# A change to a kernel

A Trainium2 kernel in raw Bass. Each change is traced through the code before it is run; then its result is given, and at the end why.

## The inputs

From the reference program:

~~~python
D_MODEL = 1024
BATCH = 1
SEQ = 256
DEPTH = 1
NSA_HEADS = 8
NSA_KV_GROUPS = 2
NSA_HPG = NSA_HEADS // NSA_KV_GROUPS
NSA_HEAD_DIM = 64
CMP_BLOCK = 32
CMP_STRIDE = 16
CMP_HIDDEN = 256
SLC_BLOCK = 64
SLC_TOPK = 16
WINDOW = 512
Q_BLOCK = 128
GDN_HEADS = 4
GDN_HEAD_DIM = 128
GDN_CONV = 4
GDN_CHUNK = 64
N_EXPERTS = 32
TOP_K = 4
D_EXPERT = 1024
SWIGLU_LIMIT = 7.0
SWIGLU_ALPHA = 1.702
MOE_ROW_BLOCK = 256
EPS = 1e-6
NEG = -1e30
NSA_WIDTH = NSA_HEADS * NSA_HEAD_DIM
NSA_KV_WIDTH = NSA_KV_GROUPS * NSA_HEAD_DIM
GDN_WIDTH = GDN_HEADS * GDN_HEAD_DIM
MIX_WIDTH = NSA_WIDTH + GDN_WIDTH
IN_SPLITS = (NSA_WIDTH, NSA_KV_WIDTH, NSA_KV_WIDTH, NSA_KV_WIDTH, NSA_KV_WIDTH, NSA_KV_WIDTH,
             NSA_KV_WIDTH, 3 * NSA_HEADS, 3 * GDN_WIDTH, GDN_WIDTH, GDN_HEADS, GDN_HEADS)
IN_WIDTH = sum(IN_SPLITS)
kernel_name = 'hybrid_nsa_gdn_moe_block'
~~~

The reference program's inputs, by name, type and shape:

~~~text
x: float32 [1, 256, 1024]
attn_norm_g: float32 [1, 1024]
w_in: float32 [1, 1024, 3360]
nsa_q_norm_g: float32 [1, 64]
nsa_kc_norm_g: float32 [1, 64]
nsa_ks_norm_g: float32 [1, 64]
nsa_kw_norm_g: float32 [1, 64]
cmp_k_pos: float32 [1, 32, 64]
cmp_k_w1: float32 [1, 2048, 256]
cmp_k_b1: float32 [1, 256]
cmp_k_w2: float32 [1, 256, 64]
cmp_k_b2: float32 [1, 64]
cmp_v_pos: float32 [1, 32, 64]
cmp_v_w1: float32 [1, 2048, 256]
cmp_v_b1: float32 [1, 256]
cmp_v_w2: float32 [1, 256, 64]
cmp_v_b2: float32 [1, 64]
nsa_out_norm_g: float32 [1, 512]
gdn_conv_w: float32 [1, 4, 1536]
gdn_a_log: float32 [1, 4]
gdn_dt_bias: float32 [1, 4]
gdn_out_norm_g: float32 [1, 128]
w_out: float32 [1, 1024, 1024]
ffn_norm_g: float32 [1, 1024]
router_w: float32 [1, 1024, 32]
router_b: float32 [1, 32]
exp_w_gate: float32 [1, 32, 1024, 1024]
exp_b_gate: float32 [1, 32, 1024]
exp_w_up: float32 [1, 32, 1024, 1024]
exp_b_up: float32 [1, 32, 1024]
exp_w_down: float32 [1, 32, 1024, 1024]
exp_b_down: float32 [1, 32, 1024]
~~~

## The kernel

This version passes the check below. Parts that the changes do not touch are left out, as marked.

~~~python
from contextlib import ExitStack
import concourse.bass as bass
from concourse import mybir
F32 = mybir.dt.float32
I32 = mybir.dt.int32
ACT = mybir.ActivationFunctionType
ALU = mybir.AluOpType
AX = mybir.AxisListType
P = 128
SEQ = 256
D = 1024
T2 = SEQ // P
# ... lines 13 to 16 left out
NE = 32
# ... lines 18 to 20 left out
SLOTS = 10
PAIRS = NE // 2
BODY = 5
LAPS = 6
SINGLY = 24
TURNS = (PAIRS - 1) // BODY
CHUNKS = 12
# ... lines 28 to 30 left out
C_ID = 0
# ... lines 32 to 51 left out
B_AL = B_RB + NE
# ... lines 53 to 60 left out
LAST_USER = {("qkv", 1): "q0", ("qkv", 3): "q1", ("qkv", 5): "q2", ("uc", 1): "c", ("ub", 1): "b", ("ua", 1): "a",
# ... lines 62 to 67 left out
assert len(EXPERT_RING) == SLOTS and CHUNKS * BODY == SLOTS * LAPS and 1 + BODY * TURNS == PAIRS
def slab_plan():
    uses, landed, plan = [0] * SLOTS, [0] * SLOTS, {}
    for i, name in enumerate(SLABS):
        s = i % FRONT_SLOTS
        landed[s] += 16 * PIECES.get(name, 1)
        plan[name] = (s, landed[s], uses[s])
        uses[s] += 1
    for name, s in REGIONS.items():
        plan[name] = (s, 0, 0)
        uses[s] += 1
    return plan, uses, landed
# ... lines 80 to 118 left out
    used, plan, turn = [0] * 8, {}, 0
# ... lines 120 to 128 left out
def hybrid_block(nc, a, out):
    slab, front_uses, front_landed = slab_plan()
    bank = bank_plan()
# ... lines 132 to 137 left out
    with ctx:
# ... lines 139 to 141 left out
        def sem(name):
            if name not in sems:
                sems[name] = ctx.enter_context(nc.semaphore(name))
            return sems[name]
# ... lines 146 to 156 left out
        rw = tables[:, C_END + B_END:C_END + B_END + KC * NE]
        vnew_ = tables[:, C_ONE + 3072:]
        assert C_END + B_END + KC * NE <= C_ONE + 3072
# ... lines 160 to 177 left out
        ident = marks[:, C_ID:C_ID + P]
# ... lines 179 to 256 left out
        posm = stat(2 * (NE + 1)).rearrange("p (t n) -> p t n", t=T2)
        gates = stat(2 * (NE + 1)).rearrange("p (t n) -> p t n", t=T2)
# ... lines 259 to 263 left out
        m_hT = [nsa[:, 512:1024], nsa[:, 1024:1536]]
        m_g = nsa[:, 1536:2048]
        m_sg = nsa[:, 2048:2560]
        m_gs = m_g
        m_uc = nsa[:, 2560:3072]
        m_act = m_sg
        m_aT = nsa[:, 3072:3584]
# ... lines 271 to 275 left out
        m_gT = nsa[0:NE, 5504:5760].rearrange("p (t n) -> p t n", t=T2)
        ps = [ctx.enter_context(nc.psum_tensor(f"bank{b}", [P, 512], F32)) for b in range(8)]
        bG, bU, bA, bT1, bT2, bD, bS0, bS1 = ps
        scatter_bank = ((bS0, bT2), (bS1, bT1))
# ... lines 280 to 283 left out
        def ringv(s):
            return late[s] if s in late else ring[:, PLACE[s] * 4096:(PLACE[s] + 1) * 4096]
        def pairv(s):
            return nsa[:, 6144:] if s in late else ring[:, PLACE[s] * 4096:(PLACE[s] + 2) * 4096]
        def signal_of(job):
            if job in LAST_USER:
                s, _, uses = slab[LAST_USER[job]]
                return freed[s], uses + 1
            b = bank[job][0]
            return bank_full[b], fulls[job]
        def full(eng, job):
            eng.wait_ge(*signal_of(job))
            return ps[bank[job][0]]
        def read(ins, job):
            ins.then_inc(bank_read[bank[job][0]], 1)
        def copied(eng, job):
            b, n = bank[job]
            eng.wait_ge(bank_read[b], n + 1)
        def chunk(r, turn, j):
            k = j % SLOTS
            s = EXPERT_RING[k]
            lap = r * ((6 * NE + SLOTS - 1 - k) // SLOTS) + turn * LAPS + j // SLOTS
            return s, lap + front_uses[s], lap * 16 + (front_landed[s] + 16)
        def second_half(j):
            k = j % SLOTS
            s = EXPERT_RING[k]
            n = j // SLOTS + 1 if j < SINGLY else len([i for i in range(SINGLY) if i % SLOTS == k]) + 1
            return front_landed[s] + 16 * n
# ... lines 312 to 317 stand in the diff
            return ap.rearrange("p a b -> p (a b)")
        w_in = a["w_in"][0]
        wi = w_in.rearrange("(c p) n -> p c n", p=P)
        w_out = a["w_out"][0]
        wexp = [a[n][0].rearrange("e (p h c) f -> e h p (c f)", h=2, p=P)
                for n in ("exp_w_gate", "exp_w_up", "exp_w_down")]
        whole = [a[n][0].rearrange("e (p r) f -> e p (r f)", p=P) for n in ("exp_w_gate", "exp_w_up", "exp_w_down")]
        def rows_of_runs(v):
            return v.rearrange("p (q h c) -> p h c q", h=2, c=4)
        def place_of_runs(v):
            return v.rearrange("p (h c q) -> p h c q", h=2, c=4)
        block = ctx.enter_context(nc.Block())
        @block.sync
        def _(sp):
            cols = {"q0": 1304, "q1": 1816, "q2": 2328, "b": 512, "a": 0, "z": 2840}
            def load(name):
                s, _, uses = slab[name]
                if uses > 0:
                    sp.wait_ge(freed[s], uses)
                dst = ringv(s)
                v = dst.rearrange("p (c n) -> p c n", c=KC)
                if name in cols:
                    sp.dma_start(v, wi[:, :, cols[name]:cols[name] + 512]).then_inc(landed[s], 16)
                elif name == "c":
                    sp.dma_start(v[:, :, 0:280], wi[:, :, 1024:1304]).then_inc(landed[s], 16)
                    sp.dma_start(v[:, :, 280:288], wi[:, :, 3352:3360]).then_inc(landed[s], 16)
                elif name in ("w1k", "w1v"):
                    src = a["cmp_k_w1" if name == "w1k" else "cmp_v_w1"][0]
                    sp.dma_start(dst.rearrange("p (j n) -> p j n", j=16),
                                 src.rearrange("(j p) n -> p j n", p=P)).then_inc(landed[s], 16)
                elif name == "wo_gdn":
                    sp.dma_start(dst.rearrange("p (k n) -> p k n", k=4),
                                 w_out[512:1024, :].rearrange("(k p) n -> p k n", p=P)).then_inc(landed[s], 16)
                else:
                    v = w_out[0:512, :].rearrange("(g k d) n -> g d k n", g=2, k=4)
                    for g in range(2):
                        sp.dma_start(dst[64 * g:64 * g + 64, :].rearrange("p (k n) -> p k n", k=4),
                                     v[g]).then_inc(landed[s], 16)
            def row(lo, n, name, signal, part=(0, P), table=bc):
                sp.dma_start(table[part[0]:part[0] + part[1], lo:lo + n],
                             a[name][0].partition_broadcast(part[1])).then_inc(sem(signal), 16)
            xi = a["x"][0].rearrange("(t p) d -> t p d", p=P)
            sp.dma_start(xt[:, 0, :], xi[0]).then_inc(sem("x0_landed"), 16)
            sp.dma_start(gain, a["attn_norm_g"][0].partition_broadcast(P)).then_inc(sem("gain_landed"), 16)
            sp.dma_start(xt[:, 1, :], xi[1]).then_inc(sem("x1_landed"), 16)
            sp.dma_start(marks[:, :], a["const_table"][:, 0:C_ONE]).then_inc(sem("ident_landed"), 16)
# ... lines 364 to 367 left out
            sp.dma_start(cst[:, C_ONE:], a["const_table"][:, C_ONE:]).then_inc(sem("const_landed"), 16)
            sp.dma_start(vec[V_CONV:V_CONV + 48, :],
                         a["gdn_conv_w"][0].rearrange("j (m p) -> (j m) p", p=P)).then_inc(sem("vec_landed"), 16)
            sp.dma_start(vec[V_OUTG:V_OUTG + 4, :].rearrange("k (g d) -> k g d", g=2),
                         a["nsa_out_norm_g"][0].rearrange("(g k d) -> k g d", g=2, k=4)).then_inc(sem("vec_landed"), 16)
            for v, nm in enumerate(("cmp_k_pos", "cmp_v_pos")):
                sp.dma_start(vec[V_POS + 16 * v:V_POS + 16 * v + 16, :].rearrange("j (i d) -> j i d", i=2),
                             a[nm][0].rearrange("(j i) d -> j i d", i=2)).then_inc(sem("vec_landed"), 16)
            sp.dma_start(vec[V_FG:V_FG + 8, :],
# ... lines 377 to 385 left out
            row(B_RB, NE, "router_b", "late_rows")
            row(B_B1, 256, "cmp_k_b1", "late_rows", part=(0, 64), table=bcc)
            row(B_B1, 256, "cmp_v_b1", "late_rows", part=(64, 64), table=bcc)
            row(B_B2, DH, "cmp_k_b2", "late_rows", table=bcc)
            row(B_B2 + DH, DH, "cmp_v_b2", "late_rows", table=bcc)
            for v, nm in enumerate(("cmp_k_w2", "cmp_v_w2")):
                sp.dma_start(w2[:, 2 * v * DH:2 * (v + 1) * DH].rearrange("p (j n) -> p j n", j=2),
                             a[nm][0].rearrange("(j p) n -> p j n", p=P)).then_inc(sem("w2_landed"), 16)
            sp.dma_start(rw[:, :].rearrange("p (c n) -> p c n", c=KC),
                         a["router_w"][0].rearrange("(c p) n -> p c n", p=P)).then_inc(sem("rw_landed"), 16)
            for i, nm in enumerate(("exp_b_down", "exp_b_gate", "exp_b_up")):
                sp.dma_start(btab[NE * i:NE * (i + 1), :], a[nm][0]).then_inc(sem("btab_landed"), 16)
            for name in SLABS[5:]:
                load(name)
            full(sp, ("hidT",))
            sp.dma_start(gain2, a["ffn_norm_g"][0].partition_broadcast(P)).then_inc(sem("gain2_landed"), 16)
            def halves(r, turn, lo, hi):
                for j in range(lo, hi):
                    s, uses, _ = chunk(r, turn, j)
                    sp.wait_ge(freed[s], uses)
                    sp.dma_start(ringv(s), wexp[j % 6 // 2][turn * (2 * BODY) + j // 6, j % 2]).then_inc(landed[s], 16)
            def chunks(r, turn, lo, hi):
                for j in range(lo, hi, 2):
                    s, uses, _ = chunk(r, turn, j + 1)
# ... lines 410 to 428 stand in the diff
                    sp.wait_ge(sem("added"), 4 * (PAIRS - 1) + 2 * hf + t + 1)
                    sp.dma_start(oo[t][:, 512 * hf:512 * hf + 512], xt[:, t, 512 * hf:512 * hf + 512])\
                        .then_inc(sem("out_written"), 16)
            sp.wait_ge(sem("counts_ready"), 1)
            most = sp.value_load(cnt_i[0:1, 0:1], min_val=0, max_val=SEQ)
            with sp.Fori(1, ROUNDS) as r:
                with sp.If(most > r * CAP):
                    chunks(r, 0, 0, CHUNKS)
                    with sp.Fori(0, TURNS) as turn:
                        chunks(r, turn, CHUNKS, CHUNKS * (BODY + 1))
                    sp.wait_ge(sem("added"), (r + 1) * (4 * PAIRS))
                    sp.wait_ge(sem("out_written"), (r + 3) * 16)
                    sp.dma_start(out[0].rearrange("(t p) d -> p t d", p=P), xt).then_inc(sem("out_written"), 16)
            sp.wait_ge(sem("out_written"), 4 * 16)
        @block.tensor
        def _(pe):
            order = iter(pe_front_order())
            def take(job):
                nxt = next(order)
                assert nxt == job, (nxt, job)
# ... lines 449 to 455 left out
            for t in range(T2):
                pe.wait_ge(sem("h_ready"), t + 1)
                for i in range(2):
                    o = take(("hT", t, i))
                    for c in range(4):
                        m = pe.transpose(o[:, c * P:(c + 1) * P], h[:, t, (4 * i + c) * P:(4 * i + c + 1) * P], ident)
                    done(m, ("hT", t, i))
            def natural(job, t, name, n):
                s, val, _ = slab[name]
                w = ringv(s).rearrange("p (c n) -> p c n", c=KC)
# ... lines 466 to 472 left out
            def qkv(i):
                s, val, _ = slab[f"q{i // 2}"]
                w = ringv(s).rearrange("p (c n) -> p c n", c=KC)
# ... lines 476 to 483 left out
            def turn4(job, cols):
                o = take(job)
                for hd in range(4):
                    m = pe.transpose(o[:, hd * P:(hd + 1) * P], cols(hd), ident)
                done(m, job)
            def heads(job, lhs, rhs):
                o = take(job)
                for hd in range(4):
                    n = len(lhs)
                    for i in range(n):
                        m = pe.matmul(o[:, hd * P:(hd + 1) * P], lhs[i][:, hd, :], rhs[i][:, hd, :],
# ... lines 495 to 500 left out
            done(pe.transpose(o[:, 0:V_END], vec[0:V_END, :], ident[0:V_END, 0:V_END]), ("vecT",))
# ... lines 502 to 518 left out
            def turn_nsa(t):
# ... lines 520 to 522 left out
                for b in range(2):
                    m = pe.transpose(o[:, b * P:(b + 1) * P], two_heads(nrm[:, t, 8 + 2 * b:10 + 2 * b, :]), ident)
# ... lines 525 to 543 left out
            def values(p):
                t, b, _ = steps[2 * p]
# ... lines 546 to 552 left out
            def cmp_hidden():
                pe.wait_ge(sem("cx_ready"), 1)
                (sk, vk, _), (sv, vv, _) = slab["w1k"], slab["w1v"]
# ... lines 556 to 558 left out
                for j in range(8):
                    for hf in range(2):
                        for v, s in ((0, sk), (1, sv)):
                            row = 64 * v + 32 * hf
                            m = pe.matmul(o[row:row + 32, 0:256], two_heads(cx[:, v, 8 * hf + j]),
                                          ringv(s).rearrange("p (j n) -> p j n", j=16)[:, 8 * hf + j, :],
# ... lines 565 to 569 left out
            for i, (t, b, g) in enumerate(steps):
# ... lines 571 to 577 left out
                elif i == 6:
                    o = take(("cmpT",))
                    for v in range(2):
                        for tt in range(T2):
                            m = pe.transpose(o[:, v * SEQ + tt * P:v * SEQ + (tt + 1) * P],
                                             ub[:, tt, v * P:(v + 1) * P], ident)
# ... lines 584 to 618 left out
            def cmp_hidden_turned():
                pe.wait_ge(sem("hid_ready"), 1)
                o = take(("hidT",))
                for j in range(2):
                    m = pe.transpose(o[:, j * P:(j + 1) * P], hid[:, j * P:(j + 1) * P], ident)
# ... lines 624 to 633 left out
            def cmp_keys_turned():
                pe.wait_ge(sem("kcn_ready"), 1)
                o = take(("kcT",))
                done(pe.transpose(o[0:64, 0:64], kcn[0:64, :], ident[0:64, 0:64]), ("kcT",))
# ... lines 638 to 644 left out
            def cmp_weights(t):
                pe.wait_ge(sem("pc_ready"), t + 1)
                o = take(("pcT", t))
                for k in range(4):
                    m = pe.transpose(o[0:64, k * P:(k + 1) * P], two_heads(pc[:, k, :, :]), ident)
# ... lines 650 to 688 left out
            def project(name, t, n):
                lo, sl = {"yg": (4, "wo_gdn"), "yn": (0, "wo_nsa")}[name]
                s, val, _ = slab[sl]
                w = ringv(s).rearrange("p (k n) -> p k n", k=4)
# ... lines 693 to 708 left out
            def router(t):
# ... lines 710 to 712 left out
                for c in range(KC):
                    m = pe.matmul(o[:, 0:NE], x2T[:, c, t * P:(t + 1) * P], rw[:, c * NE:(c + 1) * NE],
# ... lines 715 to 754 left out
            pe.matmul(o[:, 0:NE], strict, chosen[:, 0, :], start=True, stop=True)
            pe.matmul(o[:, NE:3 * NE].rearrange("p (w n) -> p w n", w=2), ones,
                      bcast(chosen[:, 0:1, :], [P, 2, NE]), start=True, stop=False, skip_group_check=True)
            pe.wait_ge(sem("mask_ready"), T2)
            pe.matmul(o[:, NE:2 * NE], strict, chosen[:, 1, :], start=False, stop=True, skip_group_check=True)
            m = pe.matmul(o[:, 2 * NE:3 * NE], ones, chosen[:, 1, :], start=False, stop=True, skip_group_check=True)
# ... lines 761 to 767 left out
            def gather(buf, m, first=False):
                pe.wait_ge(sem("sel_ready"), m + 1)
                if not first:
                    pe.wait_ge(sem("hg_read"), m)
                for t in range(T2):
                    for hf in range(2):
                        i = pe.matmul(bA[64 * hf:64 * hf + 64, :], m_sel[buf][:, t, :], h2[:, t, 512 * hf:512 * hf + 512],
                                      start=(t == 0), stop=(t == 1), skip_group_check=True)
                i.then_inc(sem("gathered"), 1)
            def turn_rows(m, first=False):
                pe.wait_ge(sem("hg_read"), m + 1)
                if not first:
                    pe.wait_ge(sem("eT_read"), m)
                for j in range(4):
                    i = pe.transpose(bT1[:, j * P:(j + 1) * P], m_hg[:, j * P:(j + 1) * P], ident)
                i.then_inc(sem("rows_turned"), 1)
            def in_runs(w, fh):
                return w.rearrange("p (q h c) -> p h q c", h=2, c=4)[:, fh]
            def biases(buf):
                for fh in range(2):
                    for w, o in enumerate((bG, bU)):
# ... lines 789 to 798 stand in the diff
                        pe.wait_ge(landed[s], second_half(j))
# ... lines 800 to 806 stand in the diff
                            wc = w[:, c, 512 * fh:512 * fh + 512] if o is bD else in_runs(w[:, c, :], fh)
                            i = pe.matmul(o[64 * fh:64 * fh + 64, :], lt, wc,
                                          start=(opens and cc == 0), stop=(cc == 7), skip_group_check=True)
                            if fh == 1 and c == 3:
                                i.then_inc(freed[s], 1)
                return i
            def pair(r, turn, i, opens=False, last=False):
                it = r * PAIRS + turn * BODY + i
# ... lines 815 to 827 stand in the diff
                            i = pe.transpose(bS0[:, t * P:(t + 1) * P], m_selw[:, t, :], ident)
# ... lines 829 to 843 stand in the diff
                        i = pe.matmul(scatter_bank[hf][t][:, :], m_selwT[:, t, :], m_y[:, 512 * hf:512 * hf + 512],
                                      start=True, stop=not opens)
                        if opens:
                            i = pe.matmul(scatter_bank[hf][t][:, :], m_gT[0:NE, t, :], btab[0:NE, 512 * hf:512 * hf + 512],
                                          start=False, stop=True)
                        i.then_inc(sem("scattered"), 1)
            gather(0, 0, first=True)
            turn_rows(0, first=True)
            banks_out(0, 1, 4, 5, 6, 7)
            pair(0, 0, 0)
            with pe.Fori(0, TURNS - 1) as turn:
                for i in range(1, BODY + 1):
                    pair(0, turn, i)
            for i in range(1, BODY + 1):
                pair(0, TURNS - 1, i, opens=(i == 1), last=(i == BODY))
            pe.wait_ge(sem("counts_ready"), 1)
# ... lines 860 to 867 stand in the diff
                            pair(r, turn, i)
        @block.scalar
        def _(act):
            nchain = [0]
            def link(ins):
                nchain[0] += 1
                ins.then_inc(sem("act_chain"), 1)
                act.wait_ge(sem("act_chain"), nchain[0])
            def act_(o, i, f, **k):
                return nc.scalar.activation(o, i, f, **k)
            def copy(o, i):
                return nc.scalar.activation(o, i, ACT.Copy)
            def root(ap, wait, sqrt, n=1):
                act.wait_ge(sem(wait), n)
                act_(ap, ap, ACT.Sqrt).then_inc(sem(sqrt), 1)
            def evac(job, dst, src):
                for d_, s_ in zip(dst, src):
                    ins = copy(d_, s_)
                read(ins, job)
            def evac4(job, dst):
                o = full(act, job)
# ... lines 889 to 900 left out
            read(copy(vT[:, :], o[:, 0:V_END]), ("vecT",))
# ... lines 902 to 1000 left out
            def ev_OT(t):
                o = full(act, ("OT", t))
                copy(oraw[:, t], o[:, :].rearrange("p (h n) -> p h n", h=4))
# ... lines 1004 to 1041 left out
            root(rsn[:, 1:2], "rsn_ready", "rsn_sqrt", 2)
            evac4(("oT", 0), mixT[:, 4:8, 0:P])
            evac4(("o", 1), og[:, 1])
            root(sso[:, 1, :], "sso_ready", "sqo_ready", 2)
            evac4(("oT", 1), mixT[:, 4:8, P:2 * P])
            for t in range(T2):
                copied(act, ("yg", t, 1))
                act_(h2[:, t, :], xt[:, t, :], ACT.Square, accum_out=ssx2[:, t:t + 1]).then_inc(sem("ssx2_ready"), 1)
                for i in range(2):
                    evac4(("x2T", t, i), x2T[:, 4 * i:4 * i + 4, t * P:(t + 1) * P])
                root(ssx2[:, t:t + 1], "msx2_ready", "rms2_ready", t + 1)
                act.wait_ge(sem("rstd2_ready"), t + 1)
                nc.scalar.mul(place_of_runs(h2[:, t, :]), rows_of_runs(xt[:, t, :]), ssx2[:, t:t + 1])\
                    .then_inc(sem("h2_scaled"), 1)
            act.wait_ge(sem("lgm_ready"), 1)
            act_(lg, lg, ACT.Exp).then_inc(sem("lge_ready"), 1)
            def rows_out(m, first=False):
                act.wait_ge(sem("gathered"), m + 1)
                if not first:
                    act.wait_ge(sem("rows_turned"), m)
                copy(m_hg, bA[:, :]).then_inc(sem("hg_read"), 1)
# ... lines 1063 to 1084 stand in the diff
            turned_out(0, 0)
            pair(0, 0, 0)
            with act.Fori(0, TURNS - 1) as turn:
# ... lines 1088 to 1100 stand in the diff
                            pair(r, turn, i)
        @block.gpsimd
        def _(pool):
            nchain = [0]
            def link(ins):
                nchain[0] += 1
                ins.then_inc(sem("pool_chain"), 1)
                pool.wait_ge(sem("pool_chain"), nchain[0])
            G = nc.gpsimd
            told = {}
            def link_as(ins, name):
                told[name] = told.get(name, 0) + 1
                ins.then_inc(sem(name), 1)
                pool.wait_ge(sem(name), told[name])
            link_as(G.memset(cin[:, :, 0:3], 0.0), "cin_zeroed")
            for v in (vcb, kcb, pc):
                link(G.memset(v, 0.0))
            link_as(G.memset(kbd, 0.0), "zeroed")
            pool.wait_ge(sem("rw_landed"), 16)
            copied(pool, ("vecT",))
            rw8 = rw[:, :].rearrange("p (c n) -> p c n", c=KC)
            link_as(G.tensor_tensor(rw8, rw8, bcast(vT[:, V_FG:V_FG + 8].unsqueeze(2), [P, KC, NE]), ALU.mult), "rw_ready")
# ... lines 1123 to 1127 left out
            for lv in range(1, LEVELS):
# ... lines 1129 to 1137 left out
                if lv == 1:
# ... lines 1139 to 1144 left out
                    for v in range(2):
                        for g in range(2):
                            pairs = cz[:, v, g, :].rearrange("p (c j i) -> p j c i", j=8, i=2)[:, :, :, 0]
                            for u in range(2):
                                rows = vT[:, V_POS + 16 * v + 8 * u:V_POS + 16 * v + 8 * u + 8].unsqueeze(2)
                                ins = G.tensor_tensor(cx[:, v, 8 * u:8 * u + 8, g, 0:NCMP],
                                                      pairs[:, :, u:u + NCMP], bcast(rows, [P, 8, NCMP]), ALU.add)
# ... lines 1152 to 1174 left out
        def _(dve):
# ... lines 1176 to 1182 left out
            def link_as(ins, name):
                told[name] = told.get(name, 0) + 1
# ... lines 1185 to 1189 left out
            def rstd(ap, n, wait, sqrt, name=None):
                link_as(V.tensor_scalar(ap, ap, 1.0 / n, EPS, ALU.mult, ALU.add), wait)
# ... lines 1192 to 1207 left out
            def conv(i):
                copied(dve, ("qkv", i))
                for tap in range(4):
                    for u in range(2):
# ... lines 1212 to 1216 left out
                        else:
                            ins = V.scalar_tensor_tensor(out=cv[:, m, :], in0=src, scalar=w, in1=cv[:, m, :],
                                                         op0=ALU.mult, op1=ALU.add)
# ... lines 1220 to 1226 left out
            link(V.tensor_tensor(gdt, uc[:, :, 152:156], bcast(bc[:, B_DT:B_DT + 4].unsqueeze(1), [P, T2, 4]), ALU.add))
# ... lines 1228 to 1232 left out
            link_as(V.tensor_scalar(sc32, sc32, 1.0, None, ALU.add), "sc1_ready")
            dve.wait_ge(sem("ln_ready"), 1)
            link(V.tensor_tensor(gg, gg, gdt, ALU.add))
# ... lines 1236 to 1244 left out
            for t in range(T2):
# ... lines 1246 to 1251 left out
                link_read(V.tensor_tensor(dec4[:, t], ov, bcast(cst[:, C_DM:C_DM + P].unsqueeze(1), [P, 4, P]), ALU.add), ("gb", t))
# ... lines 1253 to 1257 left out
            def nsa_norm(t):
# ... lines 1259 to 1261 left out
                link(V.tensor_reduce(ssn[:, t, :], sq, AX.X, ALU.add))
# ... lines 1263 to 1270 left out
            def l2_squares(k):
# ... lines 1272 to 1276 left out
                link(V.tensor_reduce(s_, sq, AX.X, ALU.add))
                c = 1.0 if k else float(HD)
                link_as(V.tensor_scalar(s_, s_, c, c * EPS, ALU.mult, ALU.add), "ssq_ready")
# ... lines 1280 to 1290 left out
            def step_scores(i):
# ... lines 1292 to 1298 left out
                for k in range(2):
                    o = full(dve, ("s", t, b, g, k))
                    link_read(V.scalar_tensor_tensor(out=p_[:, 2 * k:2 * k + 2, 0:n],
                                                     in0=o[:, 0:2 * n].rearrange("p (q s) -> p q s", q=2),
                                                     scalar=DH ** -0.5, in1=bcast(mask.unsqueeze(1), [P, 2, n]),
                                                     op0=ALU.mult, op1=ALU.add), ("s", t, b, g, k))
# ... lines 1305 to 1316 left out
            for i in range(len(steps)):
# ... lines 1318 to 1334 left out
                elif i == 6:
                    l2_scale(0)
                    for t in range(T2):
                        m0 = vnew[:, t]
                        link(V.tensor_tensor(m0, bst4[:, t], bcast(cst[:, C_M0:C_M0 + P].unsqueeze(1), [P, 4, P]), ALU.mult))
                        link_as(V.tensor_tensor(invU[t], bcast(ident.unsqueeze(1), [P, 4, P]), m0, ALU.subtract), "U_ready")
                step_weights(i)
            def cmp_scores(t):
                ov = full(dve, ("sc", t))[:, 0:128].rearrange("p (h c) -> p h c", h=8)
                link_read(V.scalar_tensor_tensor(out=smc[t], in0=ov, scalar=DH ** -0.5,
                                                 in1=bcast(cst[:, C_CA + 16 * t:C_CA + 16 * t + 16].unsqueeze(1), [P, 8, 16]),
                                                 op0=ALU.mult, op1=ALU.add), ("sc", t))
                link(V.tensor_reduce(mc, smc[t], AX.X, ALU.max))
                link_as(V.tensor_tensor(smc[t], smc[t], bcast(mc.unsqueeze(2), [P, 8, 16]), ALU.subtract), "smc_ready")
            def cmp_weights(t):
# ... lines 1350 to 1352 left out
                link(V.tensor_reduce(dc, smc[t], AX.X, ALU.add))
# ... lines 1354 to 1362 left out
            for lv in range(1, LEVELS):
                if lv == 1:
                    dve.wait_ge(sem("late_rows"), 16 * LATE_ROWS)
                    o = full(dve, ("hid",))
                    for v in range(2):
                        r0 = 64 * v
                        link(V.tensor_tensor(hid[r0:r0 + 32, :], o[r0:r0 + 32, 0:256], bcc[r0:r0 + 32, B_B1:B_B1 + 256],
                                             ALU.add))
                    for v in range(2):
                        r0 = 64 * v
                        ins = V.tensor_tensor(hid[r0:r0 + 32, :], hid[r0:r0 + 32, :], o[r0 + 32:r0 + 64, 0:256], ALU.add)
# ... lines 1374 to 1388 left out
                elif lv == 3:
                    o = full(dve, ("cmp2",))
                    link_read(V.tensor_tensor(kv2[0:64, :], o[0:64, 0:128], bcc[0:64, B_B2:B_B2 + 128], ALU.add), ("cmp2",))
                    link(V.tensor_tensor(kcn[0:64, :], kv2[0:64, 0:64], kv2[0:64, 0:64], ALU.mult))
                    link(V.tensor_reduce(ssk[0:64, :], kcn[0:64, :], AX.X, ALU.add))
# ... lines 1394 to 1406 left out
            def gdn_squares(t):
                copied(dve, ("o", t))
                link(V.tensor_tensor(osc[:, t], og[:, t], og[:, t], ALU.mult))
                link(V.tensor_reduce(sso[:, t, :], osc[:, t], AX.X, ALU.add))
# ... lines 1411 to 1415 left out
            def add_nsa(t, n):
                o = full(dve, ("yn", t, n))
                xs = xt[:, t, n * 512:(n + 1) * 512]
                link_read(V.scalar_tensor_tensor(out=xs, in0=o[:, :], scalar=rsn[:, t:t + 1], in1=xs,
                                                 op0=ALU.mult, op1=ALU.add), ("yn", t, n))
            def add_gdn(t, n):
                o = full(dve, ("yg", t, n))
                xs = xt[:, t, n * 512:(n + 1) * 512]
                link_read(V.tensor_tensor(xs, xs, o[:, :], ALU.add), ("yg", t, n))
# ... lines 1425 to 1427 left out
            def logits(t):
                o = full(dve, ("lg", t))
                link_read(V.scalar_tensor_tensor(out=lg[:, t, :], in0=o[:, 0:NE], scalar=ssx2[:, t:t + 1],
                                                 in1=bc[:, B_RB:B_RB + NE], op0=ALU.mult, op1=ALU.add), ("lg", t))
            def choose(t):
                link(V.max(m8[:, t, :], lg[:, t, :]))
                thr = bcast(m8[:, t, 3:4], [P, NE])
                V.tensor_tensor(eq_[:, t, :], lg[:, t, :], thr, ALU.is_equal)
                link(V.tensor_tensor(gt_[:, t, :], lg[:, t, :], thr, ALU.is_gt))
                link(V.tensor_reduce(need[:, t:t + 1], gt_[:, t, :], AX.X, ALU.add))
                link(V.tensor_tensor_scan(cum[:, t, :], ones[:, 0:NE], eq_[:, t, :], need[:, t:t + 1], ALU.mult, ALU.add))
                link(V.scalar_tensor_tensor(out=eq_[:, t, :], in0=cum[:, t, :], scalar=4.0, in1=eq_[:, t, :],
                                            op0=ALU.is_le, op1=ALU.mult))
                link_as(V.tensor_tensor(chosen[:, t, :], gt_[:, t, :], eq_[:, t, :], ALU.add), "mask_ready")
# ... lines 1442 to 1454 left out
            add_gdn(0, 1)
            add_gdn(1, 0)
            second_rstd(0)
            add_gdn(1, 1)
            link(V.memset(posm, 0.0))
            link(V.memset(gates, 0.0))
            logits(0)
            choose(0)
            second_rstd(1)
            logits(1)
            choose(1)
            link_as(V.tensor_tensor(lg, lg, bcast(m8[:, :, 0:1], [P, T2, NE]), ALU.subtract), "lgm_ready")
            o = full(dve, ("pos",))
            link(V.scalar_tensor_tensor(out=posm[:, :, 0:NE], in0=o[:, 0:64].rearrange("p (t n) -> p t n", t=T2),
                                        scalar=1.0, in1=chosen, op0=ALU.add, op1=ALU.mult))
            iota = marks[:, C_IO:C_IO + CAP]
            def select(buf, e):
                for t in range(T2):
                    ins = V.tensor_scalar(m_sel[buf][:, t, :], iota, posm[:, t, bass.ds(e, 1)], None, ALU.is_equal)
                ins.then_inc(sem("sel_ready"), 1)
# ... lines 1475 to 1481 stand in the diff
                    n = it * 2 + par
                    if par == 0:
                        for t in range(T2):
                            for u in range(2):
                                ins = V.tensor_scalar(m_selw[:, t, u * CAP:(u + 1) * CAP], iota,
                                                      posm[:, t, bass.ds(e0 + u, 1)],
                                                      gates[:, t, bass.ds(e0 + u, 1)], ALU.is_equal, ALU.mult)
# ... lines 1489 to 1505 stand in the diff
                    dve.wait_ge(sem("added"), it * 4)
                for hf in range(2):
                    for t in range(T2):
                        dve.wait_ge(sem("scattered"), it * 4 + (2 * hf + t + 1))
                        xs = xt[:, t, 512 * hf:512 * hf + 512]
                        V.tensor_tensor(xs, xs, scatter_bank[hf][t][:, :], ALU.add).then_inc(sem("added"), 1)
            select(0, 0)
            link_read(V.tensor_reduce(cmax, full(dve, ("pos",))[:, 64:96], AX.X, ALU.max), ("pos",))
            link_as(V.tensor_copy(cnt_i[:, :], cmax), "counts_ready")
            dve.wait_ge(sem("lge_ready"), 1)
            link(V.tensor_tensor(lg, lg, chosen, ALU.mult))
            link(V.tensor_reduce(gsum, lg, AX.X, ALU.add))
# ... lines 1518 to 1531 stand in the diff
                    pair(r, 0, 0)
                    with dve.Fori(0, TURNS) as turn:
                        for i in range(1, BODY + 1):
                            pair(r, turn, i)
                    dve.wait_ge(sem("out_written"), (r + 4) * 16)
                    V.tensor_scalar(cmax, cmax, 1.0, None, ALU.mult)
LATE_ROWS = 7
_INS = ['x', 'attn_norm_g', 'w_in', 'nsa_q_norm_g', 'nsa_kc_norm_g', 'nsa_ks_norm_g', 'nsa_kw_norm_g',
        'cmp_k_pos', 'cmp_k_w1', 'cmp_k_b1', 'cmp_k_w2', 'cmp_k_b2', 'cmp_v_pos', 'cmp_v_w1', 'cmp_v_b1',
        'cmp_v_w2', 'cmp_v_b2', 'nsa_out_norm_g', 'gdn_conv_w', 'gdn_a_log', 'gdn_dt_bias', 'gdn_out_norm_g',
        'w_out', 'ffn_norm_g', 'router_w', 'router_b', 'exp_w_gate', 'exp_b_gate', 'exp_w_up', 'exp_b_up',
        'exp_w_down', 'exp_b_down']
def const_table():
    import numpy as np
    c = np.zeros((P, C_END), np.float32)
    i, j = np.arange(P)[:, None], np.arange(P)[None, :]
    c[:, C_ID:C_ID + P] = i == j
    c[:, C_ONE:C_ONE + P] = 1.0
    c[:, C_TRI:C_TRI + P] = i <= j
    c[:, C_STR:C_STR + P] = i < j
# ... lines 1552 to 1579 left out
~~~

## The check

Each version is built for the chip and then run in the instruction-level simulator with its race detector on. The run must end, and the outputs must be finite and agree with the reference within bounds. A version can fail by a data race, a semaphore race, a deadlock, NaN or inf, wrong values, a read of memory that it has not written, or a refusal by the build. The simulator fills memory that was never written with NaN and refuses most reads of bytes that still belong to an earlier tile.

## Change 1, to the kernel above

~~~diff
--- before.py
+++ after.py
@@ -312,6 +312,8 @@
         def used(eng, r, turn, j):
             s, uses, _ = chunk(r, turn, j)
             eng.wait_ge(freed[s], uses + 1)
+        def left_out(r):
+            return 0 if isinstance(r, int) else 1
         def bcast(ap, shape):
             return ap.to_broadcast(shape)
         def two_heads(ap):
@@ -410,19 +412,21 @@
                     sp.wait_ge(freed[s], uses)
                     s = chunk(r, turn, j)[0]
                     sp.dma_start(pairv(s), whole[j % 6 // 2][turn * (2 * BODY) + j // 6]).then_inc(landed[s], 16)
-            def last_chunk():
-                s, uses, _ = chunk(0, TURNS - 1, CHUNKS * (BODY + 1) - 1)
+            def last_half(w, name, back):
+                s, uses, _ = chunk(0, TURNS - 1, CHUNKS * (BODY + 1) - back)
                 sp.wait_ge(freed[s], uses)
                 for c in range(4):
-                    sp.dma_start(ringv(s)[:, 1024 * c:1024 * c + 1024], wexp[2][NE - 1, 1][:, 1024 * c:1024 * c + 1024])\
-                        .then_inc(sem(f"piece_landed{c}"), 16)
+                    sp.dma_start(ringv(s)[:, 1024 * c:1024 * c + 1024], wexp[w][NE - 1, 1][:, 1024 * c:1024 * c + 1024])\
+                        .then_inc(sem(f"{name}_piece_landed{c}"), 16)
             halves(0, 0, 0, SINGLY)
             chunks(0, 0, SINGLY, CHUNKS * (BODY + 1))
             for turn in range(1, TURNS - 1):
                 chunks(0, turn, CHUNKS, CHUNKS * (BODY + 1))
             chunks(0, TURNS - 1, CHUNKS, CHUNKS * (BODY + 1) - 6)
-            halves(0, TURNS - 1, CHUNKS * (BODY + 1) - 6, CHUNKS * (BODY + 1) - 1)
-            last_chunk()
+            halves(0, TURNS - 1, CHUNKS * (BODY + 1) - 6, CHUNKS * (BODY + 1) - 3)
+            last_half(1, "up", 3)
+            halves(0, TURNS - 1, CHUNKS * (BODY + 1) - 2, CHUNKS * (BODY + 1) - 1)
+            last_half(2, "down", 1)
             oo = out[0].rearrange("(t p) d -> t p d", p=P)
             for hf in range(2):
                 for t in range(T2):
@@ -789,10 +793,10 @@
                         rows = slice(NE * (w + 1), NE * (w + 2))
                         pe.matmul(o[64 * fh:64 * fh + 64, :], m_eb[buf][rows, :], in_runs(btab[rows, :], fh),
                                   start=True, stop=False, skip_group_check=True)
-            def stream(o, r, turn, j0, lhs, opens=False, pieces=False):
+            def stream(o, r, turn, j0, lhs, opens=False, pieces=False, blocks=None):
                 for j in (j0, j0 + 1):
                     s, _, val = chunk(r, turn, j)
-                    apart = pieces and j == CHUNKS * (BODY + 1) - 1
+                    apart = pieces and {CHUNKS * (BODY + 1) - 3: "up", CHUNKS * (BODY + 1) - 1: "down"}.get(j)
                     if j == j0:
                         pe.wait_ge(landed[s], val)
                     elif j < SINGLY or pieces and not apart:
@@ -800,7 +804,9 @@
                     w = ringv(s).rearrange("p (c f) -> p c f", c=4)
                     for c in range(4):
                         if apart:
-                            pe.wait_ge(sem(f"piece_landed{c}"), 16)
+                            pe.wait_ge(sem(f"{apart}_piece_landed{c}"), 16)
+                        if blocks and j == j0 and c % 2 == 0:
+                            pe.wait_ge(sem("aT_read"), blocks + c // 2)
                         cc = (j - j0) * 4 + c
                         lt = lhs[:, (cc % 4) * P + (cc // 4) * CAP:(cc % 4) * P + (cc // 4) * CAP + CAP]
                         for fh in range(2):
@@ -815,13 +821,15 @@
                 j0 = CHUNKS * i
                 for par in range(2):
                     n = it * 2 + par
-                    m = n + r
+                    m = n + r - left_out(r)
+                    final = last and par == 1
                     pe.wait_ge(sem("eb_ready"), m + 1)
                     biases(par)
                     pe.wait_ge(sem("eT_read"), m + 1)
                     for w, o in enumerate((bG, bU)):
-                        stream(o, r, turn, j0 + 6 * par + 2 * w, m_hT[par], pieces=(last and par == 1))
-                    gather(1 - par, m + 1)
+                        stream(o, r, turn, j0 + 6 * par + 2 * w, m_hT[par], pieces=final)
+                    if not final:
+                        gather(1 - par, m + 1)
                     if par == 0:
                         pe.wait_ge(sem("selw_ready"), it + 1)
                         for t in range(T2):
@@ -829,15 +837,22 @@
                             if opens:
                                 i = pe.transpose(bS0[0:NE, (2 + t) * P:(3 + t) * P], gates[:, t, 0:NE], ident)
                         i.then_inc(sem("selw_turned"), 1)
-                    pe.wait_ge(sem("act_ready"), n + 1)
-                    for j in range(4):
-                        i = pe.transpose(bT2[:, j * P:(j + 1) * P], m_act[:, j * P:(j + 1) * P], ident)
-                    i.then_inc(sem("act_turned"), 1)
-                    turn_rows(m + 1)
-                    pe.wait_ge(sem("aT_read"), n + 1)
-                    stream(bD, r, turn, j0 + 6 * par + 4, m_aT, opens=True, pieces=(last and par == 1))
+                    if final:
+                        for k in range(2):
+                            pe.wait_ge(sem("act_ready"), n + 1 + k)
+                            for j in (2 * k, 2 * k + 1):
+                                i = pe.transpose(bT2[:, j * P:(j + 1) * P], m_act[:, j * P:(j + 1) * P], ident)
+                            i.then_inc(sem("act_turned"), 1)
+                    else:
+                        pe.wait_ge(sem("act_ready"), n + 1 + left_out(r))
+                        for j in range(4):
+                            i = pe.transpose(bT2[:, j * P:(j + 1) * P], m_act[:, j * P:(j + 1) * P], ident)
+                        i.then_inc(sem("act_turned"), 1)
+                        turn_rows(m + 1)
+                        pe.wait_ge(sem("aT_read"), n + 1 + left_out(r))
+                    stream(bD, r, turn, j0 + 6 * par + 4, m_aT, opens=True, pieces=final, blocks=(n + 1 if final else None))
                 pe.wait_ge(sem("selwT_read"), it + 1)
-                pe.wait_ge(sem("eT_read"), it * 2 + (r + 3))
+                pe.wait_ge(sem("eT_read"), it * 2 + (r + (2 if last else 3 - left_out(r))))
                 for hf, y_ready in enumerate(("y0_read", "y1_read")):
                     pe.wait_ge(sem(y_ready), it * 2 + 2)
                     for t in range(T2):
@@ -860,8 +875,8 @@
             most = pe.value_load(cnt_i[0:1, 0:1], min_val=0, max_val=SEQ)
             with pe.Fori(1, ROUNDS) as r:
                 with pe.If(most > r * CAP):
-                    gather(0, r * (NE + 1))
-                    turn_rows(r * (NE + 1))
+                    gather(0, r * (NE + 1) - 1)
+                    turn_rows(r * (NE + 1) - 1)
                     pair(r, 0, 0)
                     with pe.Fori(0, TURNS) as turn:
                         for i in range(1, BODY + 1):
@@ -1063,22 +1078,29 @@
             def turned_out(buf, m):
                 act.wait_ge(sem("rows_turned"), m + 1)
                 copy(m_hT[buf], bT1[:, :]).then_inc(sem("eT_read"), 1)
-            def pair(r, turn, i, opens=False):
+            def pair(r, turn, i, opens=False, last=False):
                 it = r * PAIRS + turn * BODY + i
                 for par in range(2):
                     n = it * 2 + par
-                    m = n + r
+                    m = n + r - left_out(r)
                     act.wait_ge(sem("gate_read"), n + 1)
                     act_(m_sg, m_g, ACT.Sigmoid, scale=1.702).then_inc(sem("sg_ready"), 1)
-                    rows_out(m + 1)
+                    if not (last and par == 1):
+                        rows_out(m + 1)
                     if par == 0:
                         act.wait_ge(sem("selw_turned"), it + 1)
                         if opens:
                             copy(m_gT, bS0[0:NE, 256:512].rearrange("p (t n) -> p t n", t=T2))
                         copy(m_selwT, bS0[:, 0:256].rearrange("p (t n) -> p t n", t=T2)).then_inc(sem("selwT_read"), 1)
-                    act.wait_ge(sem("act_turned"), n + 1)
-                    copy(m_aT, bT2[:, :]).then_inc(sem("aT_read"), 1)
-                    turned_out(1 - par, m + 1)
+                    if last and par == 1:
+                        for k in range(2):
+                            act.wait_ge(sem("act_turned"), n + 1 + k)
+                            copy(m_aT[:, 256 * k:256 * k + 256], bT2[:, 256 * k:256 * k + 256]).then_inc(sem("aT_read"), 1)
+                    else:
+                        act.wait_ge(sem("act_turned"), n + 1 + left_out(r))
+                        copy(m_aT, bT2[:, :]).then_inc(sem("aT_read"), 1)
+                    if not (last and par == 1):
+                        turned_out(1 - par, m + 1)
                     used(act, r, turn, CHUNKS * i + 6 * par + 5)
                     copy(m_y[64 * par:64 * par + 64, 0:512], bD[0:64, :]).then_inc(sem("y0_read"), 1)
             rows_out(0, first=True)
@@ -1088,13 +1110,13 @@
                 for i in range(1, BODY + 1):
                     pair(0, turn, i)
             for i in range(1, BODY + 1):
-                pair(0, TURNS - 1, i, opens=(i == 1))
+                pair(0, TURNS - 1, i, opens=(i == 1), last=(i == BODY))
             act.wait_ge(sem("counts_ready"), 1)
             most = act.value_load(cnt_i[0:1, 0:1], min_val=0, max_val=SEQ)
             with act.Fori(1, ROUNDS) as r:
                 with act.If(most > r * CAP):
-                    rows_out(r * (NE + 1))
-                    turned_out(0, r * (NE + 1))
+                    rows_out(r * (NE + 1) - 1)
+                    turned_out(0, r * (NE + 1) - 1)
                     pair(r, 0, 0)
                     with act.Fori(0, TURNS) as turn:
                         for i in range(1, BODY + 1):
@@ -1475,7 +1497,7 @@
                 V.tensor_tensor(m_eb[buf], bcast(marks[:, bass.ds(e + (C_ID + NE), 1)], [P, CAP]),
                                 bcast(marks[:, bass.ds(e + (C_ID + 2 * NE), 1)], [P, CAP]), ALU.add)\
                     .then_inc(sem("eb_ready"), 1)
-            def pair(r, turn, i, head=False):
+            def pair(r, turn, i, head=False, last=False):
                 it = r * PAIRS + turn * BODY + i
                 e0 = turn * (2 * BODY) + 2 * i
                 for par in range(2):
@@ -1489,17 +1511,25 @@
                         ins.then_inc(sem("selw_ready"), 1)
                     used(dve, r, turn, CHUNKS * i + 6 * par + 1)
                     V.tensor_scalar(m_g, bG[:, :], 7.0, None, ALU.min).then_inc(sem("gate_read"), 1)
-                    select(1 - par, e0 + (par + 1))
+                    final = last and par == 1
+                    if not final:
+                        select(1 - par, e0 + (par + 1))
                     dve.wait_ge(sem("sg_ready"), n + 1)
                     V.tensor_tensor(m_gs, m_g, m_sg, ALU.mult).then_inc(sem("gs_done"), 1)
                     used(dve, r, turn, CHUNKS * i + 6 * par + 3)
-                    V.tensor_scalar(m_uc, bU[:, :], -7.0, 7.0, ALU.max, ALU.min).then_inc(sem("up_read"), 1)
-                    dve.wait_ge(sem("gs_done"), n + 1)
-                    dve.wait_ge(sem("up_read"), n + 1)
-                    V.scalar_tensor_tensor(out=m_act.rearrange("p (c q) -> p q c", c=4),
-                                           in0=m_uc.rearrange("p (q c) -> p q c", c=4), scalar=1.0,
-                                           in1=m_gs.rearrange("p (q c) -> p q c", c=4), op0=ALU.add, op1=ALU.mult)\
-                        .then_inc(sem("act_ready"), 1)
+                    for k in range(2 if final else 1):
+                        cs = slice(2 * k, 2 * k + 2) if final else slice(0, 4)
+                        done_ = n + 1 + k + left_out(r)
+                        V.tensor_scalar(m_uc.rearrange("p (q c) -> p q c", c=4)[:, :, cs],
+                                        bU[:, :].rearrange("p (q c) -> p q c", c=4)[:, :, cs], -7.0, 7.0, ALU.max, ALU.min)\
+                            .then_inc(sem("up_read"), 1)
+                        dve.wait_ge(sem("gs_done"), n + 1)
+                        dve.wait_ge(sem("up_read"), done_)
+                        V.scalar_tensor_tensor(out=m_act.rearrange("p (c q) -> p q c", c=4)[:, :, cs],
+                                               in0=m_uc.rearrange("p (q c) -> p q c", c=4)[:, :, cs], scalar=1.0,
+                                               in1=m_gs.rearrange("p (q c) -> p q c", c=4)[:, :, cs],
+                                               op0=ALU.add, op1=ALU.mult)\
+                            .then_inc(sem("act_ready"), 1)
                     used(dve, r, turn, CHUNKS * i + 6 * par + 5)
                     V.tensor_copy(m_y[64 * par:64 * par + 64, 512:1024], bD[64:128, :]).then_inc(sem("y1_read"), 1)
                 if not head:
@@ -1518,14 +1548,16 @@
             link(V.reciprocal(gsum, gsum))
             link(V.tensor_tensor(gates[:, :, 0:NE], lg, bcast(gsum.unsqueeze(2), [P, T2, NE]), ALU.mult))
             pair(0, 0, 0, head=True)
-            with dve.Fori(0, TURNS) as turn:
+            with dve.Fori(0, TURNS - 1) as turn:
                 for i in range(1, BODY + 1):
                     pair(0, turn, i)
+            for i in range(1, BODY + 1):
+                pair(0, TURNS - 1, i, last=(i == BODY))
             most = dve.value_load(cnt_i[0:1, 0:1], min_val=0, max_val=SEQ)
             with dve.Fori(1, ROUNDS) as r:
                 with dve.If(most > r * CAP):
                     dve.wait_ge(sem("out_written"), (r + 3) * 16)
-                    dve.wait_ge(sem("gathered"), r * (NE + 1))
+                    dve.wait_ge(sem("gathered"), r * (NE + 1) - 1)
                     V.tensor_scalar(posm, posm, float(-CAP), None, ALU.add).then_inc(sem("shifted"), 1)
                     dve.wait_ge(sem("shifted"), r)
                     select(0, 0)
~~~

### Trace

1. The diff, hunk by hunk:
   - `left_out(r)`: 0 for a Python int, 1 for a loop register.
   - sync queue: `last_half` sends two half slabs in four pieces each. Semaphores `up_piece_landed{c}` and `down_piece_landed{c}`.
   - `stream`: the `apart` lookup, and `blocks` waits on `aT_read`.
   - PE `pair`: `m` renumbered. The last half drops `gather` and `turn_rows`, and its transposes into bT2 go in two groups with two `act_turned` increments. The `eT_read` wait changes.
   - PE rounds: gather numbers shift by one.
   - ACT `pair`: the last half copies bT2 to `m_aT` in two 256-column copies, and skips `rows_out` and `turned_out`.
   - ACT rounds: same shift.
   - DVE `pair`: the last half drops `select`, and splits `m_uc` and `m_act` by column class. Its last turn is unrolled, and the `gathered` wait shifts.

2. Pieces. Is the right slab split? `CHUNKS * (BODY + 1)` is 72. In the last turn the last expert's chunks are 66, 67 (gate), 68, 69 (up) and 70, 71 (down). `72 - 3` = 69 has weight index 69 % 6 // 2 = 1 (up) and half 1. `72 - 1` = 71 has index 2 and half 1. `wexp[w][NE - 1, 1]` agrees, as 20 + 69 // 6 = 31. The sync queue issues 66, 67, 68, 69 in pieces, 70, then 71 in pieces, so no chunk is missed or sent twice.

3. Does `landed` of slot index 9 now fall short for someone? Chunk 69 no longer increments it. Odd chunks are waited on only when `j < SINGLY` or `pieces and not apart`; 69 is now apart and waits on `up_piece_landed{c}` at 16. In later rounds the `j < SINGLY` waits ask for values met early in round 0. Chunk 67 still waits `second_half(67)` = front + 16 * 3, from singly sent 7 and 17 plus 67 itself. Counts agree.

4. Gather numbering. Round 0: the opening gather 0, then one per half except the last: numbers 0..31, 32 in all. Round 1 opens with `r * (NE + 1) - 1` = 32. Its first half has n = 32 and m = 32 + 1 - 1 = 32. Round 2 opens with 65; round 1 made 33 (32..64). `sel_ready`, `eb_ready`, `hg_read`, `rows_turned` and `eT_read` each lose exactly one, since `select`, `rows_out`, `turn_rows` and `turned_out` are skipped in the same half. The last half waits `eb_ready` 32 and `eT_read` 32, which are available. DVE's `gathered` wait of 32 in round 1 is met.

5. `eT_read` before the scatter. An ordinary pair of round 0 at it = 1 asks 2 + 3 = 5: buffers 0..4, where 4 is m + 1 for n = 3. The last pair, it = 15, asks 32. Round 1, it = 16, asks 32 + 1 + 2 = 35; its second half turns number 34, count 35. All match, so bT1 is read before the scatter overwrites it.

6. Doubled counts. In round 0 `up_read`, `act_ready`, `act_turned` and `aT_read` each rise to 33. The last half waits 32 and 33. Round 1's n = 32 waits n + 1 + 1 = 34, the next increment. `gate_read`, `sg_ready` and `gs_done` stay single and keep n + 1. No wait is unreachable, and each semaphore has one incrementing engine.

7. SBUF contents in the split. `m_act.rearrange("p (c q) -> p q c", c=4)[:, :, cs]` with `cs` = 0:2 writes columns 0..255; 2:4 writes 256..511. PE transposes blocks 0, 1 and then 2, 3, matching. Can PE's first transposes clash with DVE's second write of `m_act`? The byte ranges are disjoint. DVE's second `m_uc` write touches classes 2, 3 while the first product read 0, 1: also disjoint. The reads wait on `up_read`.

8. `m_aT`. Down blocks use columns `(cc % 4) * P + (cc // 4) * CAP`. At j0, c = 0 waits `aT_read` 32 and covers blocks 0, 1 (columns 0..255); c = 2 waits 33 and covers blocks 2, 3. ACT may write columns 256..511 while PE reads the first 256, which is disjoint. For j = 71 both waits have passed. PE's reuse of bD follows ACT's earlier `y0_read` copy, ahead of `aT_read` on ACT's FIFO, and DVE's y1 copy, ahead of `act_ready`.

9. bT2 itself is one PSUM bank: `[P, 512]` F32, 2 KiB per partition. PE in the last half:
   `pe.wait_ge(sem("act_ready"), n + 1 + k)`, two transposes into `bT2[:, j * P:(j + 1) * P]`, `act_turned` += 1. ACT: `act.wait_ge(sem("act_turned"), n + 1 + k)`, `copy(m_aT[:, 256 * k:256 * k + 256], bT2[:, 256 * k:256 * k + 256])`.
   With n = 31: PE writes columns 0..255 after `act_ready` 32 and raises `act_turned` to 32. ACT starts reading columns 0..255. PE then waits only `act_ready` 33 and writes columns 256..511 of the same bank on all 128 partitions. Does anything hold that write until ACT's first copy ends?

10. `act_ready` 33 comes from DVE's second product. DVE between 32 and 33 waits on `gs_done` 32 and `up_read` 33, both its own, and never on `aT_read`. PE's first `aT_read` wait stands in `stream`, after both transpose groups. So PE's k = 1 transposes and ACT's k = 0 read of bT2 have no path between them. Columns are disjoint, but the Trainium skill's PSUM page says two engines on one bank and quadrant at once collide even at disjoint columns, and that guarding must be by bank × quadrant, not address.

11. Could timing keep them apart? DVE's second clamp and product take several hundred nanoseconds, and so do the first transposes plus ACT's copy out of PSUM; the gap is an accident of speed and no semaphore makes it. The code before had a single group: all four transposes, one increment, one copy, and so no overlap.

12. Other banks. The bD copies use partitions 0:64 on ACT and 64:128 on DVE, different quadrants. bU is read by DVE alone while PE is past its up stream. The scatter into bT2 follows `aT_read` 33. No second fault appears.

13. Weighing. Counts, slots and contents hold in round 0 and later rounds. The one open place is bT2: PE writing its second half while ACT may read the first, unordered in the bank on all four quadrants. The forecast is a PSUM bank conflict in the last half of the last pair; the remaining doubt is whether the detector judges by bank here or by bytes.

Verdict before the run: it fails with a data race (chance of passing: 20 in 100).

### Result

The version failed with a data race.

~~~text
PsumBankConflict: PSUM bank conflict (core 0): PE WRITE(bank4) and the earlier Activation READ(bank4) both use PSUM bank 4, partitions 0-31, and nothing orders them: the earlier instruction is Activation instruction #347 and engine PE is only synchronized with Activation instructions through #346.
Prior Instruction I-5352 : ACT Activation wait:S[act_turned]>=32 out=[dt.float32@nsa_set+3072:[[14336, 128], [1, 256]]] in=[dt.float32@bank4_set:[[512, 128], [1, 256]], 0, 1, 0] func=ActivationFunctionType.Copy  update:S[aT_read]++1
Current Instruction I-3426 :  PE Matmult wait:S[act_ready]>=33 out=[dt.float32@bank4_set+256:[[512, 128], [1, 128]]] in=[dt.float32@marks_set:[[192, 128], [1, 128]], dt.float32@nsa_set+2304:[[14336, 128], [1, 128]]] start_tensor_calc=True stop_tensor_calc=True is_transpose=True tile_size=(128, 128) tile_position=(0, 0) 
~~~

## Trying a fix

Steps 9 and 10 found this: bank4 is bT2, the prior read is ACT's k = 0 copy on `act_turned` 32, and the current write is PE's k = 1 transpose on `act_ready` 33. PE needs `aT_read` 32 before that group; `n + k` supplies it.

~~~diff
--- before.py
+++ after.py
@@ -841,4 +841,5 @@
                         for k in range(2):
                             pe.wait_ge(sem("act_ready"), n + 1 + k)
+                            pe.wait_ge(sem("aT_read"), n + k)
                             for j in (2 * k, 2 * k + 1):
                                 i = pe.transpose(bT2[:, j * P:(j + 1) * P], m_act[:, j * P:(j + 1) * P], ident)
~~~

With n = 31, k = 0 waits for 31, already reached by the earlier halves, and k = 1 waits for 32, raised by ACT's first copy. That copy needs only `act_turned` 32, which PE raises before this wait, so no cycle forms. No count changes, and the split remains in all three engines. The remaining risk is a second fault hidden behind the first, perhaps in the strided `m_uc` halves or the later rounds. Chance of passing: 88 in 100.

The patched version passed the check.

The run confirms that PE's k = 1 group, held until `aT_read` 32, no longer meets ACT's first copy in bT2; the patched version was not run on a chip. The patch cures the fault. It gives up the overlap of that copy with PE's second group; a separate free bank for the group could keep it. The wait at k = 0 adds no order, and `stream`'s wait for 32 is now redundant.

## Why change 1 failed

The rule that decides the case is the one in the Trainium skill's PSUM page: two engines are kept apart by bank × quadrant, and disjoint columns do not separate them. Before the change, one group, one copy and the `aT_read` wait ahead of PE's next use of bT2 kept it.

A run on the chip can go wrong too: the page says an overlapping TensorE write and ScalarE read raise `PSUM_COLLISION`, and colliding reads mostly return wrong data. Whether these two accesses would overlap in time on a chip was not measured.

The trace in hindsight. The forecast was right. Steps 9 and 10 decided it, and both hold. Step 11's "several hundred nanoseconds" is an estimate that no printed line gives; the finding does not need it. The result settles the doubt left in step 13: the checker judges by bank and quadrant, not by bytes. The patched version passed, which bears out step 12's finding of no second fault.

To carry over. When a single fill and drain of a PSUM bank is split into two groups to overlap engines, check that the second group's write is ordered after the first group's read, or uses another bank or other quadrants; disjoint columns of one bank and quadrant do not separate two engines.
